# Pacing of the weight-sum DMAs behind the feed-forward loop

A Trainium2 kernel in Tile, reviewed for correctness before it was run.

## The reference

~~~python
import jax
import jax.numpy as jnp
from jax import lax
import numpy as np
D_MODEL = 1024
BATCH = 1
SEQ = 256
DEPTH = 1
HGRN_HEADS = 8
HGRN_DK = D_MODEL // HGRN_HEADS
HGRN_DV = D_MODEL // HGRN_HEADS
HGRN_CHUNK = 64
MOBA_HEADS = 8
MOBA_HD = D_MODEL // MOBA_HEADS
MOBA_BLOCK = 256
MOBA_TOPK = 3
MOBA_QCHUNK = 16
ROPE_THETA = 10000.0
D_FF = ((8 * D_MODEL + 3 * 256 - 1) // (3 * 256)) * 256
N_PROJ = 2 * HGRN_HEADS * HGRN_DK + 2 * HGRN_HEADS * HGRN_DV + 3 * MOBA_HEADS * MOBA_HD + 2 * D_MODEL
DN_ALPHA = (2.0 * DEPTH) ** 0.25
DN_BETA = (8.0 * DEPTH) ** -0.25
LN_EPS = 1e-5
RMS_EPS = 1e-6
kernel_name = 'hybrid_hgrn2_moba_deepnorm'
def layer_norm(x, w, b):
    xf = x.astype(jnp.float32)
    mu = jnp.mean(xf, axis=-1, keepdims=True)
    var = jnp.mean(jnp.square(xf - mu), axis=-1, keepdims=True)
    y = (xf - mu) * lax.rsqrt(var + LN_EPS) * w.astype(jnp.float32) + b.astype(jnp.float32)
    return y.astype(x.dtype)
def rms_norm(x, w):
    xf = x.astype(jnp.float32)
    y = xf * lax.rsqrt(jnp.mean(jnp.square(xf), axis=-1, keepdims=True) + RMS_EPS)
    return y * w.astype(jnp.float32)
def apply_rope(t):
    S, hd = t.shape[1], t.shape[-1]
    half = hd // 2
    inv_freq = ROPE_THETA ** (-jnp.arange(half, dtype=jnp.float32) / half)
    ang = jnp.arange(S, dtype=jnp.float32)[:, None] * inv_freq[None, :]
    cos = jnp.cos(ang)[None, :, None, :]
    sin = jnp.sin(ang)[None, :, None, :]
    tf = t.astype(jnp.float32)
    t1, t2 = tf[..., :half], tf[..., half:]
    return jnp.concatenate([t1 * cos - t2 * sin, t2 * cos + t1 * sin], axis=-1).astype(t.dtype)
def hgrn2_mixer(q, f_logit, inp, lb):
    B, S, H, dk = q.shape
    dv = inp.shape[-1]
    C = HGRN_CHUNK
    nc = S // C
    lb = lb.reshape(H, dk)
    z = f_logit.astype(jnp.float32)
    log_f = jnp.logaddexp(jnp.log(lb), jnp.log1p(-lb) + jax.nn.log_sigmoid(z))
    k = (1.0 - lb) * jax.nn.sigmoid(-z)
    qf = jax.nn.silu(q.astype(jnp.float32))
    v = inp.astype(jnp.float32)
    def to_chunks(t):
        return t.reshape(B, nc, C, H, t.shape[-1]).transpose(1, 0, 3, 2, 4)
    causal = jnp.tril(jnp.ones((C, C), dtype=bool))[:, :, None]
    def step(state, xs):
        qc, kc, vc, lfc = xs
        G = jnp.cumsum(lfc, axis=2)
        diff = G[:, :, :, None, :] - G[:, :, None, :, :]
        decay = jnp.exp(jnp.where(causal, diff, -jnp.inf))
        scores = jnp.einsum('bhtsd,bhtd,bhsd->bhts', decay, qc, kc)
        o = jnp.einsum('bhts,bhsv->bhtv', scores, vc) + jnp.einsum('bhtd,bhdv->bhtv', qc * jnp.exp(G), state)
        g_last = G[:, :, -1, :]
        new_state = jnp.exp(g_last)[..., None] * state + jnp.einsum(
            'bhsd,bhsv->bhdv', kc * jnp.exp(g_last[:, :, None, :] - G), vc)
        return new_state, o
    s0 = jnp.zeros((B, H, dk, dv), jnp.float32)
    _, o = lax.scan(step, s0, (to_chunks(qf), to_chunks(k), to_chunks(v), to_chunks(log_f)))
    return o.transpose(1, 0, 3, 2, 4).reshape(B, S, H, dv)
def moba_attention(q, k, v):
    B, S, H, hd = q.shape
    BLK = MOBA_BLOCK
    QC = MOBA_QCHUNK
    nb = -(-S // BLK)
    Sp = nb * BLK
    nq = S // QC
    topk = min(MOBA_TOPK, nb)
    scale = hd ** -0.5
    qh = q.transpose(0, 2, 1, 3)
    pad = ((0, 0), (0, 0), (0, Sp - S), (0, 0))
    kb = jnp.pad(k.transpose(0, 2, 1, 3), pad).reshape(B, H, nb, BLK, hd)
    vb = jnp.pad(v.transpose(0, 2, 1, 3), pad).reshape(B, H, nb, BLK, hd)
    k_mean = jnp.mean(kb.astype(jnp.float32), axis=3)
    gate = jnp.einsum('bhsd,bhnd->bhsn', qh.astype(jnp.float32), k_mean)
    own = jnp.arange(S) // BLK
    past = jnp.arange(nb)[None, :] < own[:, None]
    gate = jnp.where(past, gate, -jnp.inf)
    _, sel = lax.top_k(gate, topk)
    q_ch = qh.reshape(B, H, nq, QC, hd).transpose(2, 0, 1, 3, 4)
    sel_ch = sel.reshape(B, H, nq, QC, topk).transpose(2, 0, 1, 3, 4)
    gather = jax.vmap(jax.vmap(lambda blocks, ix: blocks[ix]))
    def attend(args):
        ci, qc, sc = args
        start = ci * QC
        qpos = start + jnp.arange(QC)
        ob = start // BLK
        kpos = ob * BLK + jnp.arange(BLK)
        k_own = lax.dynamic_index_in_dim(kb, ob, axis=2, keepdims=False)
        v_own = lax.dynamic_index_in_dim(vb, ob, axis=2, keepdims=False)
        k_sel = gather(kb, sc)
        v_sel = gather(vb, sc)
        s_sel = jnp.einsum('bhqd,bhqnkd->bhqnk', qc, k_sel).astype(jnp.float32) * scale
        valid = sc < (qpos // BLK)[:, None]
        s_sel = jnp.where(valid[..., None], s_sel, -jnp.inf).reshape(B, H, QC, topk * BLK)
        s_own = jnp.einsum('bhqd,bhkd->bhqk', qc, k_own).astype(jnp.float32) * scale
        s_own = jnp.where(kpos[None, :] <= qpos[:, None], s_own, -jnp.inf)
        p = jax.nn.softmax(jnp.concatenate([s_sel, s_own], axis=-1), axis=-1).astype(qc.dtype)
        p_sel = p[..., :topk * BLK].reshape(B, H, QC, topk, BLK)
        p_own = p[..., topk * BLK:]
        return (jnp.einsum('bhqnk,bhqnkd->bhqd', p_sel, v_sel)
                + jnp.einsum('bhqk,bhkd->bhqd', p_own, v_own))
    o = lax.map(attend, (jnp.arange(nq), q_ch, sel_ch))
    return o.transpose(1, 0, 3, 2, 4).reshape(B, S, H, hd)
def hybrid_layer(x, w_in, lb, hgrn_norm_w, w_branch_a, w_branch_b, b_gate, w_out,
                 ln1_w, ln1_b, w_ffn_in, w_ffn_down, ln2_w, ln2_b):
    B, S, D = x.shape
    proj = jnp.einsum('bsd,dn->bsn', x, w_in)
    sizes = (HGRN_HEADS * HGRN_DK, HGRN_HEADS * HGRN_DK, HGRN_HEADS * HGRN_DV, HGRN_HEADS * HGRN_DV,
             MOBA_HEADS * MOBA_HD, MOBA_HEADS * MOBA_HD, MOBA_HEADS * MOBA_HD, 2 * D_MODEL)
    offsets = np.cumsum(sizes)[:-1].tolist()
    hq, hf, hi, hg, mq, mk, mv, gate_logits = jnp.split(proj, offsets, axis=-1)
    o_a = hgrn2_mixer(hq.reshape(B, S, HGRN_HEADS, HGRN_DK), hf.reshape(B, S, HGRN_HEADS, HGRN_DK),
                      hi.reshape(B, S, HGRN_HEADS, HGRN_DV), lb)
    y_a = rms_norm(o_a, hgrn_norm_w.reshape(HGRN_HEADS, HGRN_DV)) * jax.nn.silu(
        hg.reshape(B, S, HGRN_HEADS, HGRN_DV).astype(jnp.float32))
    y_a = y_a.reshape(B, S, HGRN_HEADS * HGRN_DV).astype(x.dtype)
    q_b = apply_rope(mq.reshape(B, S, MOBA_HEADS, MOBA_HD))
    k_b = apply_rope(mk.reshape(B, S, MOBA_HEADS, MOBA_HD))
    y_b = moba_attention(q_b, k_b, mv.reshape(B, S, MOBA_HEADS, MOBA_HD)).reshape(B, S, MOBA_HEADS * MOBA_HD)
    z_a = jnp.einsum('bsc,cd->bsd', y_a, w_branch_a)
    z_b = jnp.einsum('bsc,cd->bsd', y_b, w_branch_b)
    g_a, g_b = jnp.split(jax.nn.sigmoid(gate_logits + b_gate), 2, axis=-1)
    mixed = jnp.einsum('bsc,cd->bsd', g_a * z_a + g_b * z_b, w_out)
    x = layer_norm(DN_ALPHA * x + mixed, ln1_w, ln1_b)
    h = jnp.einsum('bsd,df->bsf', x, w_ffn_in)
    h_gate, h_up = jnp.split(h, 2, axis=-1)
    y = jnp.einsum('bsf,fd->bsd', jax.nn.silu(h_gate) * h_up, w_ffn_down)
    return layer_norm(DN_ALPHA * x + y, ln2_w, ln2_b)
def setup_inputs(seed: int = 0) -> dict:
    key = jax.random.key(seed)
    ks = jax.random.split(key, 16)
    def nrm(k, shape, scale):
        return jax.random.normal(k, shape, jnp.float32) * scale
    d_a = HGRN_HEADS * HGRN_DV
    d_b = MOBA_HEADS * MOBA_HD
    return {
        'x': nrm(ks[0], (BATCH, SEQ, D_MODEL), 1.0),
        'w_in': nrm(ks[1], (DEPTH, D_MODEL, N_PROJ), D_MODEL ** -0.5),
        'lb_logits': nrm(ks[2], (DEPTH + 1, HGRN_HEADS * HGRN_DK), 0.1),
        'hgrn_norm_w': 1.0 + nrm(ks[3], (DEPTH, d_a), 0.02),
        'w_branch_a': nrm(ks[4], (DEPTH, d_a, D_MODEL), d_a ** -0.5),
        'w_branch_b': nrm(ks[5], (DEPTH, d_b, D_MODEL), d_b ** -0.5),
        'b_gate': nrm(ks[6], (DEPTH, 2 * D_MODEL), 0.1),
        'w_out': nrm(ks[7], (DEPTH, D_MODEL, D_MODEL), D_MODEL ** -0.5 * DN_BETA),
        'ln1_w': 1.0 + nrm(ks[8], (DEPTH, D_MODEL), 0.02),
        'ln1_b': nrm(ks[9], (DEPTH, D_MODEL), 0.02),
        'w_ffn_in': nrm(ks[10], (DEPTH, D_MODEL, 2 * D_FF), D_MODEL ** -0.5),
        'w_ffn_down': nrm(ks[11], (DEPTH, D_FF, D_MODEL), D_FF ** -0.5 * DN_BETA),
        'ln2_w': 1.0 + nrm(ks[12], (DEPTH, D_MODEL), 0.02),
        'ln2_b': nrm(ks[13], (DEPTH, D_MODEL), 0.02),
    }
def reference(x, w_in, lb_logits, hgrn_norm_w, w_branch_a, w_branch_b, b_gate, w_out,
              ln1_w, ln1_b, w_ffn_in, w_ffn_down, ln2_w, ln2_b):
    lower_bounds = jnp.cumsum(jax.nn.softmax(lb_logits.astype(jnp.float32), axis=0), axis=0)
    h = x
    for l in range(DEPTH):
        h = hybrid_layer(h, w_in[l], lower_bounds[l], hgrn_norm_w[l], w_branch_a[l], w_branch_b[l],
                         b_gate[l], w_out[l], ln1_w[l], ln1_b[l], w_ffn_in[l], w_ffn_down[l],
                         ln2_w[l], ln2_b[l])
    return h
_drawn_inputs = setup_inputs
def setup_inputs(seed=0):
    import zlib
    import numpy as np
    out = dict(_drawn_inputs(seed))
    spreads = {}
    factors = {'lb_logits': 8.0,
     'hgrn_norm_w': 24.97,
     'b_gate': 7.994,
     'ln1_w': 2.88,
     'ln1_b': 2.726,
     'ln2_w': 24.012,
     'ln2_b': 22.881,
     'w_branch_b': 3.19}
    for name, (base, spread) in spreads.items():
        noise = np.random.default_rng([zlib.crc32(name.encode()), seed]).standard_normal(out[name].shape)
        drawn = base * np.exp(spread * noise) if base else spread * noise
        out[name] = jnp.asarray(drawn.astype(out[name].dtype))
    for name, factor in factors.items():
        out[name] = (out[name] * factor).astype(out[name].dtype)
    return out
~~~

## The kernel before

This version read memory that it had not written, or went out of bounds:

~~~text
RuntimeError: Attempt to read data for sbuf tensor room_3350 (id: 285) accessed memory that's potentially conflicting with
  - xr_3007 (line 132, id: 247)
~~~

Parts that the change does not touch are left out, as marked.

~~~python
import math
from contextlib import ExitStack
import numpy as np
import concourse.bass as bass
import concourse.tile as tile
from concourse import mybir
from concourse._compat import with_exitstack
F32 = mybir.dt.float32
F32R = mybir.dt.float32r
U32 = mybir.dt.uint32
AF = mybir.ActivationFunctionType
ALU = mybir.AluOpType
PSUM = bass.MemoryType.PSUM
P = 128
T = 256
NT = T // P
D = 1024
KC = D // P
H = 8
FF = 2816
NF = FF // P
LEVELS = 7
ALPHA = 2.0 ** 0.25
LN_EPS = 1e-5
RMS_EPS = 1e-6
SCALE = P ** -0.5
NEG = -1e30
LOOKAHEAD = 3
WARM = 7
EARLY = 4
HOLD_IN = 2
KQ = 8
KW = 16
PRODUCTS = (11, "u1", "u2", "u3", 22, "u4", 21)
GATE_PRODUCTS = (11, "u1", "u3", "u2", 21, 22, "u4")
GATES_BEHIND = (0, 2, 4, 5)
SUMS = (("u3", 12), ("u1", 11), ("u2", 11), ("u4", 21), ("u3", 22, "add"), ("u1", 12, "add"),
        ("u2", "u3", "add"), ("u4", "u2", "add"))
C_COS = 0
C_SIN = C_COS + T
C_CAUSAL = C_SIN + T
C_MASK = C_CAUSAL + 3 * P
C_END = C_MASK + LEVELS * P
ORDER = np.concatenate([np.arange(P), np.arange(T - 1, P - 1, -1)])
# ... lines 45 to 63 left out
def plan():
# ... lines 65 to 69 left out
    def add(w, k0, kn, c0, n, held=False):
        steps.append((block(w, k0, kn, c0 if isinstance(c0, tuple) else (c0,), n), kn, held))
    def quarter(w, k0, c0, b):
        if isinstance(b, str):
# ... lines 74 to 100 left out
    for k in range(0, KC, 2):
        add("w_out", k, 2, 0, 1024)
    for j in range(0, EARLY, 2):
        for k in range(0, KC, 4):
            add("w_ffn_in", k, 4, (j * P, FF + j * P), 256, j < HOLD_IN)
    for j in range(EARLY, NF, 2):
        add("w_ffn_in", 0, 8, j * P, 256)
        add("w_ffn_in", 0, 8, FF + j * P, 256)
# ... lines 109 to 111 left out
    for k in range(KW, NF, 2):
        add("w_ffn_down", k, 2, 0, 1024)
    sums = summed(("w_in", 0, 3072)) + summed(*(("w_ffn_down", k, 0) for k in range(0, KW, KQ)))
    return blocks, steps, sums
@with_exitstack
def hybrid_layer_kernel(ctx: ExitStack, tc, x, xT, vecs, wts, ln1_w, ln1_b, ln2_w, ln2_b, consts, out):
    nc = tc.nc
    pool = lambda name, bufs, **kw: ctx.enter_context(tc.tile_pool(name=name, bufs=bufs, **kw))
# ... lines 120 to 126 left out
    klp = scan.enter_context(tc.tile_pool(name="klp", bufs=1))
    hd2 = scan.enter_context(tc.tile_pool(name="hd2", bufs=2))
    mm = pool("mm", 4, space=PSUM)
    aux = pool("aux", 4, space=PSUM)
    def slot(name, dt=F32):
        return big.tile([P, 2048], dt, tag="s8", name=name)
    def r32(ap):
        return ap.bitcast(F32)
    class Pair:
# ... lines 136 to 138 left out
        def __getitem__(self, key):
            u, ks, ts = key
            if isinstance(ks, int):
                i, ks = divmod(ks, KC // 2)
            else:
                i, k0 = divmod(ks.start, KC // 2)
                ks = slice(k0, k0 + ks.stop - ks.start)
            return self.parts[i][:, ks, u, ts]
        def both(self, k):
            i, k = divmod(k, KC // 2)
            return self.parts[i][:, k, :, :]
    _, loads, sums = plan()
    mixed_weights = {}
    def source(at):
# ... lines 153 to 165 left out
    def stage(pieces=None, eng=nc.vector):
# ... lines 167 to 172 left out
        view = lambda z: z.rearrange("p (k c) -> p k c", k=k)
        home, tag = (late, "late") if state.get("four") and i % 4 == 0 else (wraw, "raw")
        raw = view(home.tile([P, 2048], F32, tag=tag, name=f"raw{i}"))
        if held:
            h, l = view(slot(f"wh{i}", F32R)), view(slot(f"wl{i}", F32R))
        else:
            h = view(whi.tile([P, 2048], F32R, tag="h", name=f"wh{i}"))
            l = view(wlo.tile([P, 2048], F32R, tag="l", name=f"wl{i}"))
# ... lines 181 to 187 left out
    mark = cp.tile([P, 1], F32, tag="mark", name="mark")
    def sum_weights(behind):
        dst, src, add = sums.pop(0)
        tc.keep_in_program_order(nc.gpsimd.tensor_tensor(mark, behind, behind, op=ALU.add))
        more = dict(accum_op=ALU.add, max_dma_last_dim=2048) if add else {}
        tc.keep_in_program_order(nc.gpsimd.dma_start(source(dst), source(src), **more))
    def fetch(ahead=LOOKAHEAD):
        while state["next"] < len(loads) and len(ready) < 1 + ahead:
            list(stage())
        return ready.pop(0)
# ... lines 198 to 203 left out
    vec = cp.tile([P, 5 * H], F32, tag="vec", name="vec")
    ident = cp.tile([P, P], F32, tag="ident", name="ident")
    cst = klp.tile([P, C_END], F32, tag="cst", name="cst")
# ... lines 207 to 210 left out
    ones = klp.tile([P, P], F32R, tag="ones", name="ones")
    half = cp.tile([P, 4], F32, tag="half", name="half")
    nw = vec[:, 16:24]
    bg = vec[:, 24:40]
    lb = cp.tile([P, 2 * H], F32, tag="lb", name="lb")
    def lower_bounds():
        lbm = cp.tile([P, 4 * H], F32, tag="lbm", name="lbm")
# ... lines 218 to 220 left out
        lbe = cp.tile([P, 4 * H], F32, tag="lbe", name="lbe")
# ... lines 222 to 226 left out
    def feat_pair(name, ah=None, al=None, p=mm):
        ah, al = (xTh, xTl) if ah is None else (ah, al)
        wh, wl = fetch()
        ps = p.tile([P, 2, T], F32, tag="mm" if p is mm else "aux", name=name)
# ... lines 231 to 233 left out
    def block_product(ps, lh, ll, wh, wl, first=True, last=True):
        for k in range(KQ // 2):
            go = dict(skip_group_check=not (first and last))
            nc.tensor.matmul(ps, lh[:, k, :], wh[:, k, :], start=first and k == 0, stop=False, **go)
            nc.tensor.matmul(ps, lh[:, k, :], wl[:, k, :], start=False, stop=False, **go)
            nc.tensor.matmul(ps, ll[:, k, :], wh[:, k, :], start=False, stop=k == KQ // 2 - 1, **go)
# ... lines 240 to 261 left out
    def tok_chunk(name, evac):
        pss = [mm.tile([P, 512], F32, tag="mm", name=f"{name}_{t}") for t in range(NT)]
# ... lines 264 to 283 left out
    ET = mybir.EngineType
    with tc.manual_schedule(engines={ET.PE, ET.DVE, ET.Activation}):
        act = cp.tile([P, 2], F32, tag="act", name="act")
        nc.vector.memset(act, 0.0)
        nc.scalar.activation(act[:, 0:1], act[:, 1:2], AF.Exp)
        one = klp.tile([P, P], F32, tag="one", name="one")
        nc.vector.memset(one, 1.0)
        nc.scalar.copy(ones, one)
        warm = aux.tile([P, P], F32, tag="aux", name="warm")
# ... lines 293 to 304 left out
        hf0 = [aux.tile([P, T], F32, tag="aux", name=f"hf0{f}") for f in range(4)]
# ... lines 306 to 318 left out
    for j in range(4):
        ps = feat_pair(f"hq{j}")
        sg = hd2.tile([P, 2, T], F32, tag="sg", name=f"sgq{j}")
# ... lines 322 to 341 left out
    def hgrn_steps():
# ... lines 343 to 349 left out
        for g in range(4):
            ps = aux.tile([P, 4, P], F32, tag="aux", name=f"sd{g}")
# ... lines 352 to 361 left out
        for l in range(LEVELS):
            n = 2 ** l
            nb = 64 // n
            KL = klp.tile([P, H, P], F32, tag="kl", name=f"kl{l}")
            nc.scalar.copy(KL.rearrange("p h (b u i) -> p h b u i", u=NT, i=n), earlier(Kt, n))
            for g in range(2):
                ps = aux.tile([P, 4, P], F32, tag="aux", name=f"sc{l}_{g}")
# ... lines 369 to 386 left out
        SL = klp.tile([P, H, P], F32, tag="kl", name="SL")
        for g in range(2):
            ps = aux.tile([P, 4, P], F32, tag="aux", name=f"sc7_{g}")
# ... lines 390 to 395 left out
        for g in range(2):
            for u in range(NT):
                ps = aux.tile([P, 4, P], F32, tag="aux", name=f"o{g}{u}")
# ... lines 399 to 404 left out
                sq = hd2.tile([P, 4, P], F32, tag="sg", name=f"sq{g}{u}")
                nc.scalar.activation(sq, ps, AF.Square)
                st = sm.tile([P, 12], F32, tag="ost", name=f"ost{g}{u}")
# ... lines 408 to 415 left out
            for j in range(2):
                h0 = 4 * g + 2 * j
                pt = aux.tile([P, 2, T], F32, tag="aux", name=f"ot{g}{j}")
# ... lines 419 to 454 left out
    def quad_stage(name, ah, al, sh, sl, dst, final):
        plain = lambda t, k: (ah[:, k:k + KQ // 2, t * P:(t + 1) * P], al[:, k:k + KQ // 2, t * P:(t + 1) * P])
        mixed = lambda i: (sh[:, i], sl[:, i])
        b = [mm.tile([P, 512], F32, tag="mm", name=f"{name}{i}") for i in range(4)]
        p = hd2.tile([P, 512], F32, tag="sg", name=f"{name}p")
# ... lines 460 to 506 left out
    def rope_pair(nm, dst, j):
# ... lines 508 to 510 left out
        tmp = hd2.tile([P, 2, T], F32, tag="sg", name=f"rt{nm}{j}")
# ... lines 512 to 516 left out
    def moba_head(h):
        ps = aux.tile([P, 3 * P], F32, tag="aux", name=f"s{h}")
        nc.tensor.matmul(ps[:, 0:P], qT[:, h, 0:P], kT[:, h, 0:P], start=True, stop=True)
        nc.tensor.matmul(ps[:, P:3 * P], qT[:, h, P:T], kT[:, h, :], start=True, stop=True)
        s = hd2.tile([P, 3 * P], F32, tag="ms", name=f"ms{h}")
        st = sm.tile([P, 8], F32, tag="st", name=f"st{h}")
# ... lines 523 to 533 left out
        pt = aux.tile([P, 3 * P], F32, tag="aux", name=f"pt{h}")
        for b in range(3):
            nc.tensor.transpose(pt[:, b * P:(b + 1) * P], p[:, b * P:(b + 1) * P], ident)
        pT = hd2.tile([P, 3 * P], F32, tag="pT", name=f"pT{h}")
        nc.scalar.copy(pT, pt)
        hd = slice(h * P, (h + 1) * P)
        po = aux.tile([P, T], F32, tag="aux", name=f"po{h}")
# ... lines 541 to 549 left out
                next(heads[i + 1])
            next(heads[i])
            yield
    for c in range(2):
        for j in range(2 * c, 2 * c + 2):
            rope_pair("k", kT, j)
            side.step()
        for j in range(2 * c, 2 * c + 2):
            rope_pair("q", qT, j)
            side.step()
        for _ in tok_chunk(f"mv{c}", lambda t, ps: nc.scalar.copy(mv[:, t, c * 512:(c + 1) * 512], ps)):
            side.step()
        side.gens.append(moba_heads(4 * c))
    for j in range(4):
        side.step()
        ps = feat_pair(f"za{j}", yah[0], yal[0])
        cs = slice(2 * j, 2 * j + 2)
        nc.vector.tensor_mul(ga[:, cs, :], ps, ga[:, cs, :])
        sum_weights(ga[:, 2 * j, 0:1])
    side.drain()
    scan.close()
    late = pool("late", 1)
    gate = pool("gate", 1)
    mTh = slot("mTh", F32R).rearrange("p (k t) -> p k t", k=KC)
    mTl = slot("mTl", F32R).rearrange("p (k t) -> p k t", k=KC)
    for j in range(4):
        ps = feat_pair(f"zb{j}", ybh, ybl)
        cs = slice(2 * j, 2 * j + 2)
        nc.vector.tensor_mul(gb[:, cs, :], ps, gb[:, cs, :])
        nc.vector.tensor_add(ga[:, cs, :], ga[:, cs, :], gb[:, cs, :])
        split(mTh[:, cs, :], mTl[:, cs, :], ga[:, cs, :])
    def bcast(name, w, b):
        t = slot(name).rearrange("p (a d) -> p a d", a=2)
        nc.gpsimd.dma_start(t[:, 0, :], w[0].partition_broadcast(P))
        nc.gpsimd.dma_start(t[:, 1, :], b[0].partition_broadcast(P))
        return t
    def rows_pass(parts, lhs, t, tiles, ktot, onto=False):
        ts = slice(t * P, (t + 1) * P)
        lh, ll = lhs
        for ps, n0 in parts:
            ns = slice(n0, n0 + ps.shape[1])
            for k0, wh, wl in tiles:
                for k in range(2):
                    kk = k0 + k
                    go = dict(skip_group_check=onto)
                    nc.tensor.matmul(ps, lh(kk)[:, ts], wh[:, k, ns], start=(kk == 0), stop=False, **go)
                    nc.tensor.matmul(ps, lh(kk)[:, ts], wl[:, k, ns], start=False, stop=False, **go)
                    nc.tensor.matmul(ps, ll(kk)[:, ts], wh[:, k, ns], start=False, stop=(kk == ktot - 1), **go)
    def layer_norm(name, t, parts, res, wb, r, store=None, made=()):
        stats = sm.tile([P, len(parts), 6], F32, tag="bst", name=f"{name}s{t}")
        for i, (ps, n0) in enumerate(parts):
            ns = slice(n0, n0 + ps.shape[1])
            if n0 // 512 in made:
                nc.vector.tensor_add(r[:, ns], r[:, ns], ps)
            else:
                nc.vector.scalar_tensor_tensor(r[:, ns], res[:, ns], ALPHA, ps, op0=ALU.mult, op1=ALU.add)
            nc.vector.bn_stats(stats[:, i, :], r[:, ns])
        ag = sm.tile([P, 4], F32, tag="bag", name=f"{name}a{t}")
        nc.vector.bn_aggr(ag[:, 0:2], stats)
        nc.vector.tensor_scalar(ag[:, 2:3], ag[:, 1:2], LN_EPS, None, op0=ALU.add)
        nc.gpsimd.tensor_tensor(ag[:, 3:4], ag[:, 2:3], half[:, 0:1], op=ALU.pow)
        halves = [slice(0, 512), slice(512, D)]
        for ns in halves:
            nc.vector.scalar_tensor_tensor(r[:, ns], r[:, ns], ag[:, 0:1], wb[:, 0, ns],
                                           op0=ALU.subtract, op1=ALU.mult)
        for ns in halves:
            nc.vector.scalar_tensor_tensor(r[:, ns], r[:, ns], ag[:, 3:4], wb[:, 1, ns],
                                           op0=ALU.mult, op1=ALU.add)
            if store is not None:
                nc.sync.dma_start(store[:, ns], r[:, ns])
    def row_parts(name, widths, n0=0):
        parts = []
        for i, (p, w) in enumerate(widths):
            parts.append((p.tile([P, w], F32, tag="aux" if p is aux else "mm", name=f"{name}{i}"), n0))
            n0 += w
        return parts
    xr = slot("xr").rearrange("p (t d) -> p t d", t=NT)
    nc.gpsimd.dma_start(xr, x.rearrange("(t p) d -> p t d", p=P))
    wb1 = bcast("wb1", ln1_w, ln1_b)
    x1 = slot("x1").rearrange("p (t d) -> p t d", t=NT)
    x1p = Pair("x1p")
    ah, al = [], []
    def more_a():
        i = len(ah)
        ah.append(slot(f"ah{i}", F32R).rearrange("p (k t) -> p k t", k=KC))
        al.append(slot(f"al{i}", F32R).rearrange("p (k t) -> p k t", k=KC))
    more_a()
    araw = [slot("araw0").rearrange("p (k t) -> p k t", k=KC)]
    def norm1(t):
        layer_norm("n1", t, pss[t], xr[:, t, :], wb1, x1[:, t, :])
    def norm1_transpose(t):
        ts = slice(t * P, (t + 1) * P)
        for g in range(2):
            ps = mm.tile([P, 4, P], F32, tag="mm", name=f"x1t{t}{g}")
            for a in range(4):
                k = 4 * g + a
                nc.tensor.transpose(ps[:, a, :], x1[:, t, k * P:(k + 1) * P], ident)
            ks = slice(4 * g, 4 * g + 4)
            split(x1p[0, ks, ts], x1p[1, ks, ts], ps)
    class FfnEarly:
        def __init__(self, t, j, first, second):
            self.t, self.j, self.w = t, j, (first, second)
            self.ts = slice(t * P, (t + 1) * P)
            self.ps = mm.tile([P, 2, 256], F32, tag="mm", name=f"fe{j}{t}")
        def product(self, q):
            (wh, wl), ps, ts = self.w[q], self.ps, self.ts
            for k in range(4):
                kk = 4 * q + k
                nc.tensor.matmul(ps, x1p[0, kk, ts], wh[:, k, :], start=(kk == 0), stop=False)
                nc.tensor.matmul(ps, x1p[1, kk, ts], wh[:, k, :], start=False, stop=False)
                nc.tensor.matmul(ps, x1p[0, kk, ts], wl[:, k, :], start=False, stop=(kk == KC - 1))
        def silu(self):
            self.sg = gate.tile([P, 256], F32, tag=f"sg{self.j % 4}", name=f"se{self.j}{self.t}")
            nc.scalar.activation(self.sg, self.ps[:, 0, :], AF.Silu)
            nc.vector.tensor_mul(self.sg, self.sg, self.ps[:, 1, :])
        def transpose(self):
            pt = aux.tile([P, 2, P], F32, tag="aux", name=f"fet{self.j}{self.t}")
            for a in range(2):
                nc.tensor.transpose(pt[:, a, :], self.sg[:, a * P:(a + 1) * P], ident)
            js = slice(self.j, self.j + 2)
            nc.scalar.copy(araw[0][:, js, self.ts], pt)
            if self.t == 0:
                split(ah[0][:, js, self.ts], al[0][:, js, self.ts], pt)
    lhs = (lambda kk: mTh[:, kk, :], lambda kk: mTl[:, kk, :])
    pss = [row_parts(f"wo{t}", [(aux, 512)] * 2) for t in range(NT)]
    with tc.manual_schedule(engines={ET.PE, ET.DVE, ET.Activation}):
        tiles = [(2 * q,) + fetch(0) for q in range(4)]
        for q in range(4):
            rows_pass(pss[0], lhs, 0, tiles[q:q + 1], KC)
        prefetch(2)
        norm1(0)
        for q in range(4):
            if q == 3:
                norm1_transpose(0)
            rows_pass(pss[1], lhs, 1, tiles[q:q + 1], KC)
            if q < 2:
                prefetch(1)
        early = [ready.pop(0) for _ in range(4)]
        e = [[FfnEarly(t, 2 * i, *early[2 * i:2 * i + 2]) for i in range(2)] for t in range(NT)]
        e[0][0].product(0)
        e[0][0].product(1)
        norm1(1)
        e[0][0].silu()
        e[0][1].product(0)
        norm1_transpose(1)
        prefetch(2)
        e[0][1].product(1)
        e[0][1].silu()
        e[1][0].product(0)
        e[1][0].product(1)
        e[0][0].transpose()
        e[0][1].transpose()
        e[1][0].silu()
        e[1][1].product(0)
        e[1][1].product(1)
        e[1][0].transpose()
    e[1][1].silu()
    e[1][1].transpose()
    def wide_pair(name, p, tag):
        wh, wl = fetch()
        pss = []
        for f in range(2):
            ps = p.tile([P, 2, T], F32, tag=tag, name=f"{name}{f}")
            wcol = slice(f * P, (f + 1) * P)
            for k in range(KC):
                nc.tensor.matmul(ps, wh[:, k, wcol], x1p.both(k), start=(k == 0), stop=False)
                nc.tensor.matmul(ps[:, 0, :], wl[:, k, wcol], x1p[0, k, slice(0, T)],
                                 start=False, stop=(k == KC - 1))
            pss.append(ps)
        return pss
    kept = gate.tile([P, 2, 512], F32, tag="kept", name="kept")
    unit = lambda z: z.rearrange("p (i k t) -> p i k t", i=4, k=KQ // 2)
    spare = []
    def mixed_a(n):
        if n == 0:
            spare.extend(unit(slot(f"s{x}", F32R)) for x in "hl")
            spare.append(unit(gate.tile([P, 2048], F32R, tag="sb", name="sb")))
        a = lambda t, k: araw[n][:, k:k + KQ // 2, t * P:(t + 1) * P]
        s = kept.rearrange("p i (k t) -> p i k t", k=KQ // 2)
        nc.vector.tensor_sub(s[:, 0], a(1, 0), a(1, 4))
        nc.vector.tensor_sub(s[:, 1], a(0, 0), a(1, 0))
        for m in range(2):
            split(difference(n, m, 0), difference(n, m, 1), s[:, m])
        yield
        nc.vector.tensor_sub(s[:, 0], a(0, 0), s[:, 0])
        nc.vector.tensor_sub(s[:, 1], a(0, 4), s[:, 0])
        for m in range(2):
            split(difference(n, m + 2, 0), difference(n, m + 2, 1), s[:, m])
        yield
    def difference(n, m, part):
        if m == 0:
            return (ah, al)[part][n][:, 0:KQ // 2, P:T]
        if n == 0:
            return spare[part][:, m]
        return spare[part][:, 0] if m == 1 else spare[2][:, 2 * part + m - 2]
    state["four"] = True
    room = slot("room").rearrange("p (i f t) -> p i f t", i=4, f=2)
    for j in range(EARLY, NF, 2):
        n = j // 2 % 2
        both = []
        for _ in range(2 if sums else 0):
            sum_weights(room[:, 1 - n, 0, 0:1])
        if j in (KQ, KW):
            mixing = mixed_a(j // KQ - 1)
        for i, (nm, p, tag) in enumerate([("g", mm, "mm"), ("u", aux, "aux")]):
            pss = wide_pair(f"f{nm}{j}", p, tag)
            s = room[:, 2 * i + n, :, :]
            for f, ps in enumerate(pss):
                nc.scalar.copy(s[:, f, :], ps[:, 1, :])
                nc.vector.tensor_add(s[:, f, :], ps[:, 0, :], s[:, f, :])
            if i == 0:
                nc.scalar.activation(s, s, AF.Silu)
            both.append(s)
            if j in (KQ, KW):
                next(mixing)
        i, k = divmod(j, KC)
        if i == len(ah):
            more_a()
        if j == KQ:
            araw.append(slot("araw1").rearrange("p (k t) -> p k t", k=KC))
        a = araw[i][:, k:k + 2, :] if j < KW else both[0]
        nc.vector.tensor_mul(a, both[0], both[1])
        ts = slice(0, P) if j < KW and k < KQ // 2 else slice(0, T)
        split(ah[i][:, k:k + 2, ts], al[i][:, k:k + 2, ts], a[:, :, ts])
    pss = [row_parts("wd0", [(aux, 512)] * 2), row_parts("wd1", [(aux, 512), (aux, 256), (mm, 256)])]
    lhs = (lambda kk: ah[kk // KC][:, kk % KC, :], lambda kk: al[kk // KC][:, kk % KC, :])
    def quad_product(n, parts, n0=0):
        go = dict(skip_group_check=n > 4)
        for i in range(KW // KQ):
            wh, wl = fetch()
            plain = lambda t, k: [z[i][:, k:k + KQ // 2, t * P:(t + 1) * P] for z in (ah, al)]
            mixed = lambda m: [difference(i, m, part) for part in range(2)]
            lh, ll = (plain(0, 0), mixed(0), mixed(2), mixed(1), mixed(3), plain(1, 4), plain(0, 4))[n]
            for ps, p0 in parts:
                ns = slice(p0 - n0, p0 - n0 + ps.shape[1])
                for k in range(KQ // 2):
                    end = n < 5 and i == KW // KQ - 1 and k == KQ // 2 - 1
                    nc.tensor.matmul(ps, lh[:, k, :], wh[:, k, ns], start=n < 5 and i + k == 0, stop=False, **go)
                    nc.tensor.matmul(ps, lh[:, k, :], wl[:, k, ns], start=False, stop=False, **go)
                    nc.tensor.matmul(ps, ll[:, k, :], wh[:, k, ns], start=False, stop=end, **go)
    lo, hi = slice(0, 512), slice(512, D)
    wb2 = bcast("wb2", ln2_w, ln2_b)
    p, f, g = kept[:, 0, :], kept[:, 1, :], room[:, 0, :, :].rearrange("p f t -> p (f t)")
    quad_product(0, pss[0][:1])
    nc.scalar.copy(p, pss[0][0][0])
    quad_product(1, pss[1][1:], 512)
    for ps, p0 in pss[1][1:]:
        nc.scalar.copy(f[:, p0 - 512:p0 - 512 + ps.shape[1]], ps)
    px = mm.tile([P, 512], F32, tag="mm", name="px")
    quad_product(2, [(px, 0)])
    nc.vector.tensor_sub(p, p, px)
    quad_product(3, pss[1][:1])
    nc.scalar.copy(g, pss[1][0][0])
    quad_product(4, pss[0][1:], 512)
    quad_product(5, pss[1][:1])
    quad_product(6, pss[0][:1])
    nc.vector.tensor_sub(f, f, p)
    nc.vector.tensor_add(g, g, p)
    for t, ns, piece, op in ((0, hi, f, ALU.add), (1, lo, p, ALU.add), (1, hi, g, ALU.subtract)):
        nc.vector.scalar_tensor_tensor(x1[:, t, ns], x1[:, t, ns], ALPHA, piece, op0=ALU.mult, op1=op)
    tiles = []
    for k in range(KW, NF, 2):
        tiles.append((k,) + fetch())
        rows_pass(pss[0], lhs, 0, tiles[-1:], NF, True)
    layer_norm("n2", 0, pss[0], x1[:, 0, :], wb2, x1[:, 0, :], store=out[0:P, :], made=(1,))
    with tc.manual_schedule(engines={ET.PE}):
        rows_pass(pss[1], lhs, 1, tiles, NF, True)
    layer_norm("n2", 1, pss[1], x1[:, 1, :], wb2, x1[:, 1, :], store=out[P:T, :], made=(0, 1))
_INS = ['x', 'xT', 'vecs', 'wts', 'ln1_w', 'ln1_b', 'ln2_w', 'ln2_b', 'consts']
def kernel(**inputs):
    import concourse.bacc as _bacc
    from concourse.bass_utils import run_bass_kernel_spmd as _run
    given = {name: np.asarray(a) for name, a in inputs.items()}
    x = given['x'][0][ORDER]
    given['x'] = x
    given['xT'] = x.T.reshape(KC, P, T).transpose(1, 0, 2)
    given['vecs'] = np.concatenate([given[n].reshape(-1, P) for n in ('lb_logits', 'hgrn_norm_w', 'b_gate')]).T
    given['consts'] = shape_constants()
    given['wts'] = np.stack([
        np.concatenate([given[w][0][k0 * P:(k0 + kn) * P, c:c + n] for c in c0], 1)
        .reshape(kn, P, -1).transpose(1, 0, 2).reshape(P, -1)
        for w, k0, kn, c0, n in plan()[0]])
    nc = _bacc.Bacc("TRN2", target_bir_lowering=False, num_devices=1)
    arrays, args = {}, []
    for name in _INS:
        a = np.ascontiguousarray(given[name])
        arrays[f"in_{name}_dram"] = a
        args.append(nc.dram_tensor(f"in_{name}_dram", a.shape, mybir.dt.from_np(a.dtype), kind="ExternalInput").ap())
    args.append(nc.dram_tensor("out_0_dram", (T, D), F32, kind="ExternalOutput").ap())
    with tile.TileContext(nc, schedule_with_timeline_sim=True) as tc:
        hybrid_layer_kernel(tc, *args)
    r = _run(nc, [arrays], core_ids=[0])
    got = np.empty((1, T, D), np.float32)
    got[0, ORDER] = r.results[0]["out_0_dram"]
    return got
~~~

## The change

The down projection uses a seven-product block scheme whose summed weight blocks are prepared in DRAM by copying and accumulating DMAs on the GpSimd queue. Each sum is held back by a tiny GpSimd op that reads a value the compute engines have just produced, so these DMAs spread over the feed-forward loop and do not crowd the weight loads. In that loop the value comes from the half of `room` that the previous trip filled. The edit starts the sums at the second trip, the first one that has a previous trip to follow.

~~~diff
--- before.py
+++ after.py
@@ -746,9 +746,9 @@
     room = slot("room").rearrange("p (i f t) -> p i f t", i=4, f=2)
     for j in range(EARLY, NF, 2):
         n = j // 2 % 2
         both = []
-        for _ in range(2 if sums else 0):
+        for _ in range(2 if sums and j > EARLY else 0):
             sum_weights(room[:, 1 - n, 0, 0:1])
         if j in (KQ, KW):
             mixing = mixed_a(j // KQ - 1)
         for i, (nm, p, tag) in enumerate([("g", mm, "mm"), ("u", aux, "aux")]):
~~~

## The check

The check is the build for the chip, then a run in the instruction-level simulator with its race detector on. The run must end, and the outputs must be finite and agree with the reference within bounds. The ways it can end:

A. it passes
B. a data race: two accesses to the same memory (SBUF, PSUM or DRAM) that nothing orders, a PSUM bank conflict among them
C. a semaphore race: a wait that different increments can meet, or an increment or clear that is not ordered with a wait and can change what the wait sees
D. deadlock or hang: instructions wait on each other for ever, whether the build finds the cycle, the simulator stops, or the run times out
E. NaN or inf turns up in an output or on the way
F. wrong values: finite, but they differ from the reference by more than the check allows
G. a read of memory that was never written or still holds another tile's data, or an access out of bounds
H. the build refuses the kernel: no space, an operand or instruction that the hardware rules do not allow, or a check of the builder such as low-precision accumulation
I. the chip stops the program with an error

## The review, before the run

**First read of `room`.** With `n = j // 2 % 2`, a trip writes `room[:, 2 * i + n, :, :]` for `i` = 0 and 1. Trip j=4 has n=0 and writes units 0 and 2. Trip j=6 has n=1 and writes units 1 and 3.

The pacing read is `room[:, 1 - n, 0, 0:1]`. At j=4 that was unit 1, which nothing had written, in a slot last held by `xr`. This is the reported error.

With `j > EARLY` the first read is at j=6, on unit 0, written at j=4 by `nc.scalar.copy`, `tensor_add` and the `Silu`. At j=8 it reads unit 1, written at j=6. The alternation holds for every later trip, so no read precedes its write. The element is f=0, t=0 of the gate half, which is always covered.

**Reuse of `room`.** Unit 0 is rewritten at j=8 after the GpSimd read of j=6, and Tile orders that write after the read. The GpSimd queue may block on a sum DMA first. That DMA depends on earlier work, such as DRAM blocks and earlier sums, never on the later ACT write, so no cycle forms.

**Count of sums.** `SUMS` has eight entries. The down projection has two k-blocks (`range(0, KW, KQ)` gives 0 and 8), so it should need 16 sums. The `za` loop issues four, which leaves 12 if the hidden early calls consume exactly the eight for `w_in`.

The loop now has eight eligible trips (6 to 20), or 16 places. Twelve sums end at j=16; before they ended at j=14. The parity of `pop(0)` is unchanged, and the earlier version built.

**Deadline of the sums.** The last `w_ffn_in` fetch, at j=20 for "u", leaves three blocks staged ahead. By `PRODUCTS` these should be 11 for both k-blocks and then the first `u1`. All sums precede that stage in program order, so the loads can depend on them. Had sums remained after j=20, a load would read an unfinished block; the arithmetic excludes this unless more than 16 remained.

**Order among the DMAs.** The DMA page of the Trainium skill warns that sharing a queue does not order a DMA behind an earlier one whose bytes it uses, and that accumulates need a completion wait. `u2 += u3` and `u4 += u2` therefore rest on Tile's tracking of the DRAM blocks. The `w_in` sums use the same `sum_weights` path.

**Slots.** The edit removes two early reads and adds no tile. First writes of tag `s8` keep their order (`room`, then the `spare` halves, then `araw1`, `ah1`, `al1`), so it introduces no slot cycle.

**PSUM.** At the end `wd0` and `wd1` use four `aux` tiles and one `mm` tile, and `px` takes a second `mm`. Each part has its own bank. Products 5 and 6 add onto P3 and P0 without `start`, which is intended.

**Algebra.** With A the activations and W the weights: P1=(A21-A22)(W11+W12), P2=(A11-A21+A22)(W11+W12+W22), P3=(A11-A21)(W12+W22), P4=(A12-A11+A21-A22)W22 and P5=A22·(sum of all four blocks). C12=P4+P1-P0+P2, C21=P3+P5+P0-P2 and C22=P1-P3-P0+P2 all reduce correctly, and the signs in the final `scalar_tensor_tensor` loop match.

**Storage of differences.** Difference 0 lives in `ah[n][:, 0:4, P:T]`. Plain values skip that region through `ts = slice(0, P)` and `if self.t == 0`. `kept` is written before use. The unwritten tail of `ah[2]` (k=6, 7) is never read, since kk stops at 21.

**Reuse as `g`.** `room[:, 0]` also holds j=20's product, which `split` reads before `nc.scalar.copy(g, ...)` overwrites it. Tile orders this.

**Least trust.** The hidden `summed` and `source` deserve the least trust, together with everything after the old failure point, which that run may not have reached.

A 0.79, B 0.04, C 0.01, D 0.04, E 0.02, F 0.04, G 0.04, H 0.02, I 0.00

Forecast: A.

## The result

The version passed the check.

## Why

**The read that failed before.** The earlier run refused a read of `room` whose bytes still belonged to `xr`. The loop steps j by 2 from 4 and sets `n = j // 2 % 2`. A trip writes units n and 2 + n through `s = room[:, 2 * i + n, :, :]`. At j=4, n is 0, so the pacing read `room[:, 1 - n, 0, 0:1]` touched unit 1, which is first written at j=6. It is the only read of `room` that comes before the first write of its bytes in code order. The edit removes that read, and the check then passed. The failed run and this run together decide the cause.

**The reads that remain.** With `j > EARLY`, the first read is at j=6, where n is 1 and the index gives unit 0. Trip j=4 filled that unit with `nc.scalar.copy`, `tensor_add` and the `Silu`. At j=8 the read is of unit 1, filled at j=6. Tile tracks the tile accesses, so it puts the GpSimd read after those writes and the next rewrite after the read. Reading `room[:, n, 0, 0:1]` under the same guard would ask for unit 1 at j=6 before that trip writes it, and would bring the old fault back (not run).

**The number of sums.** `SUMS` has eight entries, so two k-blocks of the down projection need 16 if `summed` expands once per base. The `za` loop issues four. If the calls in the left-out lines take exactly the eight of `w_in`, 12 remain. Trips 6 to 20 offer 8 × 2 = 16 places, so the last sum goes out at j=16.

No call to `sum_weights` appears after the loop, so a leftover sum would never be issued and a product would use an unfinished block. A guard of `j > 10` would leave five trips, ten places, and, if 12 remain, two sums missing (not run). The pass fits a queue that empties in time, but the exact count stays with lines not shown.

**Sums against the loads that use them.** The fetch for "u" at j=20 keeps three later blocks staged. By `PRODUCTS`, with two fetches per product, these should be 11, 11 and the first `u1`. Sums that end at j=16 precede that load in code order, so Tile can make the load wait. `u2 += u3` and `u4 += u2` also need completion waits, because a shared queue does not provide them. `sum_weights` writes no semaphore itself, so the waits are Tile's. The race detector reported nothing.

**Algebra and PSUM.** The schedule of the sums must not alter the operands. `u1`, `u3`, `u2` and `u4` work out to W11+W12, W12+W22, W11+W12+W22 and the sum of all four blocks. The four output quadrants then reduce correctly. Products 5 and 6 use `start=n < 5`, so they add onto products 3 and 0. With a start there, each would have dropped the earlier product from its quadrant (not run).

**Not settled.** No run shows whether the delayed sums slow the final products. `summed`, `source`, `stage` and the body of `plan` are partly left out, so their part is inferred from the pass.

## On a chip

The DMA page of the Trainium skill says that an accumulating DMA loses a write landing between its read and its write, unless the earlier DMA's semaphore was awaited. The code leaves those waits to Tile, and the simulator's race detector was quiet. Nothing shown was run on a chip, so neither that ordering nor the pacing has been seen there.

## The review in hindsight

The forecast was right. The deciding step was the unit table for `room`: units 0 and 2 at j=4, units 1 and 3 at j=6, and a read of unit 1 at j=4 "which nothing had written". That explained the old message and showed that the first read left, unit 0 at j=6, is already filled. The second useful step was to count the places left after skipping a trip, 16 against 12 sums needed, because removing a call from a draining loop can leave work undone.

One sentence was looser than the code. "Had sums remained after j=20, a load would read an unfinished block" is true, but no later call is visible, so such a sum would never be issued at all. The count of 12 was stated as conditional on left-out calls, which was the right degree of caution. The remark about code beyond the old failure point was also fair, and the pass has now covered that code.

## What to carry to other kernels

When an instruction reads a buffer only to pace other work, treat it as a real read and check the first trip: an index such as `1 - n` names the other half, which the first trip has not filled. When a guard removes calls that drain a list, count the places left against the items, and find the first consumer of the last item. For DMAs that accumulate onto earlier DMA results, find what makes each wait for the completion of the one before, since a shared queue does not.
